# Prologue rework: gain row broadcast through the PE, narrow-weight load and split reorganised, column layout of the small projection changed

A Trainium2 kernel in Tile, reviewed for correctness before it was run.

## The reference

~~~python
import math
import jax, jax.numpy as jnp
from jax import lax
import numpy as np
D_MODEL = 2048
BATCH = 1
SEQ = 1024
DEPTH = 1
CHUNK = 64
Q_BLOCK = 128
GROUP_W = 512
D_MIX = 4 * GROUP_W
EPS = 1e-6
NEG = -1e30
GMLP_BLOCK = 128
A_GROUPS = 4
A_GDIM = GROUP_W // A_GROUPS
B_HEADS = 8
B_HDIM = GROUP_W // B_HEADS
IDX_HEADS = 8
IDX_DIM = 64
TOPK_MAX = 256
T5_BUCKETS = 32
T5_MAX_DIST = 128
C_HEADS = 4
C_NOPE = 128
C_ROPE = 64
C_VDIM = GROUP_W // C_HEADS
C_QK = C_NOPE + C_ROPE
Q_LORA = 384
KV_LORA = 128
ROPE_BASE = 10000.0
D_HEADS = 8
D_HDIM = GROUP_W // D_HEADS
D_LEFT_CHUNKS = 8
D_BAND = (D_LEFT_CHUNKS + 1) * CHUNK
REL_CLIP = 128
IN_SIZES = (
    GROUP_W, GROUP_W, GROUP_W,
    GROUP_W, B_HDIM, B_HDIM, IDX_HEADS * IDX_DIM, IDX_DIM, IDX_HEADS, GROUP_W,
    Q_LORA, KV_LORA, C_ROPE, GROUP_W,
    GROUP_W, GROUP_W, GROUP_W, GROUP_W,
)
IN_COLS = sum(IN_SIZES)
kernel_name = "chunk_causal_hybrid_head_groups"
def rms_norm(x, g):
    xf = x.astype(jnp.float32)
    y = xf * lax.rsqrt(jnp.mean(xf * xf, axis=-1, keepdims=True) + EPS)
    return (y * g.astype(jnp.float32)).astype(x.dtype)
def softmax_f32(s):
    return jax.nn.softmax(s.astype(jnp.float32), axis=-1)
def split_cols(h, sizes):
    out, o = [], 0
    for n in sizes:
        out.append(h[..., o:o + n])
        o += n
    return out
def to_blocks(a, size):
    b, s = a.shape[0], a.shape[1]
    return a.reshape(b, s // size, size, *a.shape[2:]).swapaxes(0, 1)
def from_blocks(o):
    nb, b, size = o.shape[0], o.shape[1], o.shape[2]
    return o.swapaxes(0, 1).reshape(b, nb * size, -1)
def gmlp_mixer(u, v, v_gain, w_s, b_s):
    bsz, s, _ = u.shape
    nb = s // GMLP_BLOCK
    u = jax.nn.gelu(u)
    v = rms_norm(jax.nn.gelu(v), v_gain)
    pos_chunk = jnp.arange(GMLP_BLOCK) // CHUNK
    mask = pos_chunk[None, :] <= pos_chunk[:, None]
    w = jnp.where(mask[None], w_s, 0.0)
    vb = v.reshape(bsz, nb, GMLP_BLOCK, A_GROUPS, A_GDIM)
    sg = jnp.einsum('gij,bnjgc->bnigc', w, vb) + b_s.T[None, None, :, :, None]
    return u * sg.reshape(bsz, s, GROUP_W)
def t5_bucket(rel):
    nb = T5_BUCKETS // 2
    max_exact = nb // 2
    ret = jnp.where(rel > 0, nb, 0)
    n = jnp.abs(rel)
    nf = jnp.maximum(n, 1).astype(jnp.float32)
    large = max_exact + (jnp.log(nf / max_exact) / math.log(T5_MAX_DIST / max_exact)
                         * (nb - max_exact)).astype(jnp.int32)
    large = jnp.minimum(large, nb - 1)
    return ret + jnp.where(n < max_exact, n, large)
def dsa_mixer(q, k, v, iq, ik, iw, q_gain, k_gain, t5_bias):
    bsz, s, _ = q.shape
    topk = min(TOPK_MAX, s // 4)
    q = rms_norm(q.reshape(bsz, s, B_HEADS, B_HDIM), q_gain)
    k = rms_norm(k, k_gain)
    iq = iq.reshape(bsz, s, IDX_HEADS, IDX_DIM)
    key_chunk = jnp.arange(s) // CHUNK
    starts = jnp.arange(s // Q_BLOCK) * Q_BLOCK
    def block(args):
        qb, iqb, iwb, start = args
        qpos = start + jnp.arange(Q_BLOCK)
        qchunk = qpos // CHUNK
        adm = key_chunk[None, :] <= qchunk[:, None]
        logits = jnp.einsum('bthd,bsd->bths', iqb, ik).astype(jnp.float32) * (IDX_DIM ** -0.5)
        score = jnp.einsum('bth,bths->bts', iwb.astype(jnp.float32) * (IDX_HEADS ** -0.5),
                           jax.nn.relu(logits))
        score = jnp.where(adm[None], score, -jnp.inf)
        _, idx = lax.top_k(score, topk)
        valid = (idx // CHUNK) <= qchunk[None, :, None]
        ks = jax.vmap(lambda a, i: a[i])(k, idx)
        vs = jax.vmap(lambda a, i: a[i])(v, idx)
        sc = jnp.einsum('bthd,btkd->bhtk', qb, ks).astype(jnp.float32) * (B_HDIM ** -0.5)
        bias = t5_bias[t5_bucket(idx - qpos[None, :, None])]
        sc = jnp.where(valid[:, None], sc + bias.transpose(0, 3, 1, 2).astype(jnp.float32), NEG)
        p = softmax_f32(sc).astype(vs.dtype)
        return jnp.einsum('bhtk,btkd->bthd', p, vs)
    out = lax.map(block, (to_blocks(q, Q_BLOCK), to_blocks(iq, Q_BLOCK),
                          to_blocks(iw, Q_BLOCK), starts))
    return from_blocks(out)
def rope_tables(s):
    inv = ROPE_BASE ** (-jnp.arange(0, C_ROPE, 2, dtype=jnp.float32) / C_ROPE)
    ang = jnp.arange(s, dtype=jnp.float32)[:, None] * inv[None, :]
    return jnp.cos(ang), jnp.sin(ang)
def apply_rope(x, cos, sin):
    x1, x2 = jnp.split(x.astype(jnp.float32), 2, axis=-1)
    c, s_ = cos[None, :, None], sin[None, :, None]
    return jnp.concatenate([x1 * c - x2 * s_, x1 * s_ + x2 * c], axis=-1).astype(x.dtype)
def mla_mixer(cq, ckv, krope, qa_gain, kva_gain, w_qb, w_kvb, q_gain, k_gain):
    bsz, s, _ = cq.shape
    cq = rms_norm(cq, qa_gain)
    ckv = rms_norm(ckv, kva_gain)
    q = (cq @ w_qb).reshape(bsz, s, C_HEADS, C_QK)
    kv = (ckv @ w_kvb).reshape(bsz, s, C_HEADS, C_NOPE + C_VDIM)
    k_nope, v = kv[..., :C_NOPE], kv[..., C_NOPE:]
    k = jnp.concatenate([k_nope, jnp.broadcast_to(krope[:, :, None], (bsz, s, C_HEADS, C_ROPE))], axis=-1)
    q = rms_norm(q, q_gain)
    k = rms_norm(k, k_gain)
    cos, sin = rope_tables(s)
    q = jnp.concatenate([q[..., :C_NOPE], apply_rope(q[..., C_NOPE:], cos, sin)], axis=-1)
    k = jnp.concatenate([k[..., :C_NOPE], apply_rope(k[..., C_NOPE:], cos, sin)], axis=-1)
    key_chunk = jnp.arange(s) // CHUNK
    starts = jnp.arange(s // Q_BLOCK) * Q_BLOCK
    def block(args):
        qb, start = args
        qchunk = (start + jnp.arange(Q_BLOCK)) // CHUNK
        mask = key_chunk[None, :] <= qchunk[:, None]
        sc = jnp.einsum('bthd,bshd->bhts', qb, k).astype(jnp.float32) * (C_QK ** -0.5)
        sc = jnp.where(mask[None, None], sc, NEG)
        p = softmax_f32(sc).astype(v.dtype)
        return jnp.einsum('bhts,bshd->bthd', p, v)
    out = lax.map(block, (to_blocks(q, Q_BLOCK), starts))
    return from_blocks(out)
def band_mixer(q, k, v, q_gain, k_gain, rel_bias):
    bsz, s, _ = q.shape
    nc = s // CHUNK
    q = rms_norm(q.reshape(bsz, s, D_HEADS, D_HDIM), q_gain)
    k = rms_norm(k.reshape(bsz, s, D_HEADS, D_HDIM), k_gain)
    v = v.reshape(bsz, s, D_HEADS, D_HDIM)
    pad = D_LEFT_CHUNKS * CHUNK
    kp = jnp.pad(k, ((0, 0), (pad, 0), (0, 0), (0, 0)))
    vp = jnp.pad(v, ((0, 0), (pad, 0), (0, 0), (0, 0)))
    i = jnp.arange(CHUNK)
    j = jnp.arange(D_BAND)
    dist = (pad + i)[:, None] - j[None, :]
    bias = rel_bias[jnp.clip(dist, -REL_CLIP, REL_CLIP) + REL_CLIP].transpose(2, 0, 1)
    bias = bias.astype(jnp.float32)
    def chunk(args):
        qb, c = args
        kb = lax.dynamic_slice_in_dim(kp, c * CHUNK, D_BAND, axis=1)
        vb = lax.dynamic_slice_in_dim(vp, c * CHUNK, D_BAND, axis=1)
        valid = j >= (D_LEFT_CHUNKS - c) * CHUNK
        sc = jnp.einsum('bthd,bshd->bhts', qb, kb).astype(jnp.float32) * (D_HDIM ** -0.5) + bias[None]
        sc = jnp.where(valid[None, None, None], sc, NEG)
        p = softmax_f32(sc).astype(vb.dtype)
        return jnp.einsum('bhts,bshd->bthd', p, vb)
    out = lax.map(chunk, (to_blocks(q, CHUNK), jnp.arange(nc)))
    return from_blocks(out)
def setup_inputs(seed: int = 0) -> dict:
    key = jax.random.key(seed)
    ks = jax.random.split(key, 19)
    def nrm(k, shape, scale):
        return scale * jax.random.normal(k, shape, jnp.float32)
    def gain(k, shape):
        return 1.0 + 0.05 * jax.random.normal(k, shape, jnp.float32)
    return {
        "x": nrm(ks[0], (BATCH, SEQ, D_MODEL), 1.0),
        "t5_bias": nrm(ks[1], (T5_BUCKETS, B_HEADS), 0.5),
        "norm_g": gain(ks[2], (DEPTH, D_MODEL)),
        "w_in": nrm(ks[3], (DEPTH, D_MODEL, IN_COLS), D_MODEL ** -0.5),
        "a_v_gain": gain(ks[4], (DEPTH, GROUP_W)),
        "a_ws": nrm(ks[5], (DEPTH, A_GROUPS, GMLP_BLOCK, GMLP_BLOCK), GMLP_BLOCK ** -0.5),
        "a_bs": 1.0 + nrm(ks[6], (DEPTH, A_GROUPS, GMLP_BLOCK), 0.1),
        "b_q_gain": gain(ks[7], (DEPTH, B_HDIM)),
        "b_k_gain": gain(ks[8], (DEPTH, B_HDIM)),
        "c_qa_gain": gain(ks[9], (DEPTH, Q_LORA)),
        "c_kva_gain": gain(ks[10], (DEPTH, KV_LORA)),
        "c_w_qb": nrm(ks[11], (DEPTH, Q_LORA, C_HEADS * C_QK), Q_LORA ** -0.5),
        "c_w_kvb": nrm(ks[12], (DEPTH, KV_LORA, C_HEADS * (C_NOPE + C_VDIM)), KV_LORA ** -0.5),
        "c_q_gain": gain(ks[13], (DEPTH, C_QK)),
        "c_k_gain": gain(ks[14], (DEPTH, C_QK)),
        "d_q_gain": gain(ks[15], (DEPTH, D_HDIM)),
        "d_k_gain": gain(ks[16], (DEPTH, D_HDIM)),
        "d_rel_bias": nrm(ks[17], (DEPTH, 2 * REL_CLIP + 1, D_HEADS), 0.5),
        "w_out": nrm(ks[18], (DEPTH, D_MIX, D_MODEL), D_MIX ** -0.5),
    }
def reference(x, t5_bias, norm_g, w_in, a_v_gain, a_ws, a_bs, b_q_gain, b_k_gain,
              c_qa_gain, c_kva_gain, c_w_qb, c_w_kvb, c_q_gain, c_k_gain,
              d_q_gain, d_k_gain, d_rel_bias, w_out):
    for l in range(DEPTH):
        h = rms_norm(x, norm_g[l]) @ w_in[l]
        (a_u, a_v, a_z,
         b_q, b_k, b_v, b_iq, b_ik, b_iw, b_z,
         c_q, c_kv, c_kr, c_z,
         d_q, d_k, d_v, d_z) = split_cols(h, IN_SIZES)
        y_a = gmlp_mixer(a_u, a_v, a_v_gain[l], a_ws[l], a_bs[l]) * jax.nn.silu(a_z)
        y_b = dsa_mixer(b_q, b_k, b_v, b_iq, b_ik, b_iw, b_q_gain[l], b_k_gain[l], t5_bias) * jax.nn.silu(b_z)
        y_c = mla_mixer(c_q, c_kv, c_kr, c_qa_gain[l], c_kva_gain[l], c_w_qb[l], c_w_kvb[l],
                        c_q_gain[l], c_k_gain[l]) * jax.nn.silu(c_z)
        y_d = band_mixer(d_q, d_k, d_v, d_q_gain[l], d_k_gain[l], d_rel_bias[l]) * jax.nn.silu(d_z)
        x = x + jnp.concatenate([y_a, y_b, y_c, y_d], axis=-1) @ w_out[l]
    return x
_first_inputs = setup_inputs
def setup_inputs(seed=0):
    import zlib
    import numpy as np
    out = dict(_first_inputs(seed))
    spreads = {}
    factors = {'t5_bias': 3.892,
     'a_v_gain': 7.295,
     'a_bs': 2.94,
     'b_q_gain': 8.0,
     'b_k_gain': 8.0,
     'c_qa_gain': 8.0,
     'c_kva_gain': 8.0,
     'c_q_gain': 8.0,
     'c_k_gain': 8.0,
     'd_q_gain': 8.0,
     'd_k_gain': 8.0,
     'd_rel_bias': 4.221}
    for name, (base, spread) in spreads.items():
        noise = np.random.default_rng([zlib.crc32(name.encode()), seed]).standard_normal(out[name].shape)
        drawn = base * np.exp(spread * noise) if base else spread * noise
        out[name] = __import__('jax').numpy.asarray(drawn.astype(out[name].dtype))
    for name, factor in factors.items():
        out[name] = (out[name] * factor).astype(out[name].dtype)
    return out
_narrow_inputs = setup_inputs
def setup_inputs(seed=0):
    out = dict(_narrow_inputs(seed))
    wider = {'t5_bias': 4.19, 'a_v_gain': 3.13, 'a_bs': 3.13, 'd_rel_bias': 3.47}
    for name, times in wider.items():
        mean = out[name].mean()
        out[name] = (mean + times * (out[name] - mean)).astype(out[name].dtype)
    return out
_drawn_inputs = setup_inputs
def setup_inputs(seed=0):
    import zlib
    import numpy as np
    out = dict(_drawn_inputs(seed))
    spreads = {}
    factors = {}
    for name, (base, spread) in spreads.items():
        noise = np.random.default_rng([zlib.crc32(name.encode()), seed]).standard_normal(out[name].shape)
        drawn = base * np.exp(spread * noise) if base else spread * noise
        out[name] = __import__('jax').numpy.asarray(drawn.astype(out[name].dtype))
    for name, factor in factors.items():
        out[name] = (out[name] * factor).astype(out[name].dtype)
    return out
~~~

## The kernel before

This version passed the check below.

Parts that the change does not touch are left out, as marked.

~~~python
import math
from contextlib import ExitStack
import numpy as np
import concourse.bass as bass
import concourse.tile as tile
from concourse import mybir
F32 = mybir.dt.float32
F32R = mybir.dt.float32r
BF16 = mybir.dt.bfloat16
I32 = mybir.dt.int32
AF = mybir.ActivationFunctionType
ALU = mybir.AluOpType
AX = mybir.AxisListType
PSUM = bass.MemoryType.PSUM
P = 128
SEQ = 1024
DM = 2048
KT = DM // P
NB = SEQ // P
EPS = 1e-6
NEG = -1e30
LOW = -3e38
TOPK = 256.0
A_U, A_V, A_Z = 0, 512, 1024
B_Q, B_K, B_IQ, B_IK, B_Z = 1536, 2048, 2176, 2688, 2760
C_Q, C_KR, C_Z = 3272, 3784, 3848
D_Q, D_K, D_V, D_Z = 4360, 4872, 5384, 5896
GA, GB, GC, GD = 0, 512, 1024, 1536
SW = 264
def shape_constants():
# ... lines 31 to 45 left out
    return {"c_t5": t5, "c_band": band, "c_rope": rope, "c_ident": np.eye(P, dtype=f)}
def row_bc(ap, n, off=0):
    return bass.AP(ap.tensor, ap.offset + off, [[0, P], [1, n]])
class Driver:
# ... lines 50 to 63 left out
    def step(self, th):
# ... lines 65 to 68 left out
        if callable(r):
            th[2] = r
        else:
            th[0] = self.t + (r or 0.0)
        return True
    def pump(self):
        if self.busy:
            return
        self.busy = True
        moved = True
        while moved:
            moved = False
            for th in list(self.threads):
                if self.ready(th):
                    if not self.step(th):
                        self.threads.remove(th)
                    moved = True
                    break
        self.busy = False
# ... lines 88 to 92 left out
    def window(self, gens, n):
        gens = iter(gens)
        active, more = [], True
        while True:
            while more and len(active) < n:
                g = next(gens, None)
                if g is None:
                    more = False
                else:
                    active.append([self.t, g, None])
            if not active:
# ... lines 104 to 110 left out
def build(tc, i, out, dbg=None):
    nc = tc.nc
    V, A, T, G, S = nc.vector, nc.scalar, nc.tensor, nc.gpsimd, nc.sync
    ctx = ExitStack()
    pool = lambda name, **kw: tc.tile_pool(name=name, bufs=kw.pop("bufs", 1), **kw)
    hi_prio = tc.high_priority
    drv = Driver()
    done = set()
    x_d, w_in, w_out = i["x"], i["w_in"], i["w_out"]
    dr = {}
    def dram(name, shape):
# ... lines 122 to 135 left out
    bv_d = dram("bv_d", [SEQ, 64])
    kr_d = dram("kr_d", [SEQ, 64])
    t5_d = dram("t5_d", [8, 384])
    bd_d = dram("bd_d", [8, 384])
    t5_r = dram("t5_r", [8, P, 384])
    bd_r = dram("bd_r", [8, P, 384])
    pt_d = dram("pt_d", [SEQ, DM])
    tp = ctx.enter_context(pool("tp", side="right"))
    cp = ctx.enter_context(pool("cp"))
    sp = ctx.enter_context(pool("sp"))
    wp = ctx.enter_context(pool("wp"))
    pp = ctx.enter_context(pool("pp", space=PSUM))
    pa = ctx.enter_context(pool("pa", space=PSUM))
    def bank():
        return pa.tile([P, 512], F32, tag="sc", name="sc", bufs=3)
# ... lines 151 to 157 left out
    def obank():
        return pa.tile([P, 512], F32, tag="po", name="po", bufs=1)
    ident = cp.tile([P, P], F32, name="ident")
    S.dma_start(ident, i["c_ident"])
    iw = cp.tile([P, NB, 8], F32, name="iw")
    def tok(ap, c0, n, m=None):
        v = ap.rearrange("(b p) c -> p b c", p=P)[:, :, c0:c0 + n]
        return v if m is None else v[:, 2 * m:2 * m + 2, :]
    def mm(o, l, r, start, stop):
        n = r.free_size()
        drv.t += n * 1.67e-3 if r.dtype == F32 else max(0.107, n * (0.42e-3 if n >= 256 else 1.67e-3))
        T.matmul(o, l, r, start=start, stop=stop, skip_group_check=True)
    def tr(o, t):
        drv.t += 0.109
        T.transpose(o, t, ident)
    def rsqrt(dst, a, t, V=nc.vector):
        V.tensor_scalar(dst.bitcast(I32), a.bitcast(I32), -0.5, float(0x5F3759DF), op0=ALU.mult, op1=ALU.add)
        for _ in range(3):
            V.tensor_tensor(t, dst, dst, op=ALU.mult)
            if V is G:
                V.tensor_tensor(t, t, a, op=ALU.mult)
                V.tensor_scalar(t, t, -0.5, 1.5, op0=ALU.mult, op1=ALU.add)
                V.tensor_tensor(dst, dst, t, op=ALU.mult)
            else:
                V.scalar_tensor_tensor(t, t, -0.5, a, op0=ALU.mult, op1=ALU.mult)
                V.scalar_tensor_tensor(dst, t, 1.5, dst, op0=ALU.add, op1=ALU.mult)
    def rms_scale(sums, m, d, eps=EPS, eng=None):
        V = eng or nc.vector
        a = sp.tile([P, m], F32, tag="rsa", name="rsa", bufs=2)
        t = sp.tile([P, m], F32, tag="rst", name="rst", bufs=2)
        r = sp.tile([P, m], F32, tag="rsr", name="rsr", bufs=2)
# ... lines 189 to 191 left out
    def norm_heads(dst, src, sq, m, d, gain):
        ss = sp.tile([P, m], F32, tag="nss", name="nss", bufs=2)
        A.activation(sq, src, AF.Square)
        V.tensor_reduce(ss, sq, axis=AX.X, op=ALU.add)
        r = rms_scale(ss, m, d)
        V.tensor_tensor(dst, src, r.unsqueeze(2).to_broadcast([P, m, d]), op=ALU.mult)
        V.tensor_tensor(dst, dst, gain[:, None, :].to_broadcast([P, m, d]), op=ALU.mult)
    def split(hi, lo, src):
        A.copy(hi, src)
        V.tensor_tensor(lo, src, hi.bitcast(F32), op=ALU.subtract)
    def stack(st, ps):
        split(st[0:64], st[64:128], ps[0:64])
    def stack2(a, b, ps):
        stack(a, ps)
        split(b[64:128], b[0:64], ps[64:128])
    def split_half(hi, lo, ps, a=0):
        r = slice(64 * a, 64 * a + 64)
        split(hi[r], lo[r], ps[r])
    def double(*ts, a=0):
        for t in ts:
            S.dma_start(t[64 - 64 * a:128 - 64 * a].bitcast(F32), t[64 * a:64 * a + 64].bitcast(F32))
    def bias_tables(t):
        jobs = ((i["d_rel_bias"], "c_band", bd_d, 257, 0, 0), (i["t5_bias"], "c_t5", t5_d, 32, 1176, 1568))
        for src, cname, dst, rows, at, o in jobs:
            for n, k0 in enumerate(range(0, rows, P)):
                kn = min(P, rows - k0)
                S.dma_start(t[:kn, at + 392 * n:at + 392 * n + 8], src[k0:k0 + kn])
                S.dma_start(t[:kn, at + 392 * n + 8:at + 392 * n + 392], i[cname][k0:k0 + kn])
        yield
        for src, cname, dst, rows, at, o in jobs:
            ps = bank()
            for n, k0 in enumerate(range(0, rows, P)):
                kn, c = min(P, rows - k0), at + 392 * n
                mm(ps[:8, :384], t[:kn, c:c + 8], t[:kn, c + 8:c + 392], n == 0, k0 + P >= rows)
            A.copy(t[0:8, o:o + 384], ps[:8, :384])
            S.dma_start(dst, t[0:8, o:o + 384])
        yield
    def big(tag, name):
        return tp.tile([P, 4, 512], F32R, tag=tag, name=name, bufs=8)
    xh = [[big("th", "xh") for _ in range(2)] for _ in range(4)]
    xl = [[big("tl", "xl") for _ in range(2)] for _ in range(4)]
    def xtok(t, kk, b):
        return t[kk // 4][b // 4][:, kk % 4, (b % 4) * P:(b % 4 + 1) * P]
    sopool = pool("so", side="right")
    so = sopool.__enter__().tile([P, NB, SW], F32, name="so")
    with pool("pr") as pr:
        swh = pr.tile([P, KT, SW], F32R, name="swh")
        swl = pr.tile([P, KT, SW], F32R, name="swl")
        gb = pr.tile([P, KT, P], F32, name="gb")
        iwr = pr.tile([P, KT, 8], F32, name="iwr")
        def load_sw(k):
            tag, n, ty = (("wr", 2, F32), ("wh", 3, F32R), ("wl", 3, F32R))[k // 2 % 3]
            raw = wp.tile([P, 2, 256], ty, tag=tag, name="sw", bufs=n).bitcast(F32)
            rows = w_in[k * P:(k + 2) * P]
            for c0, n, o in ((B_K, 128, 0), (B_IK, 64, 128), (C_KR, 64, 192)):
                S.dma_start(raw[:, :, o:o + n], rows[:, c0:c0 + n].rearrange("(k p) c -> p k c", p=P))
            return raw
        def split_sw(k, raw):
            hi = swh[:, k:k + 2, 0:256]
            A.copy(hi, raw)
            (V if k in (10, 14) else G).tensor_tensor(swl[:, k:k + 2, 0:256], raw, hi.bitcast(F32), op=ALU.subtract)
        banks = {}
        def small(b, k0=0, k1=KT):
            if k0 == 0:
                banks[b] = pp.tile([P, 512], F32, tag="pp", name="pp", bufs=4)
            po = banks[b]
            for k in range(k0, k1):
                lh, ll = xtok(xh, k, b), xtok(xl, k, b)
                mm(po[:, :SW], lh, swh[:, k], k == 0, False)
                mm(po[:, :SW], lh, swl[:, k], False, False)
                mm(po[:, :SW], ll, swh[:, k], False, k == KT - 1)
            if k1 == KT:
                A.copy(so[:, b], po[:, :SW])
        def load(b):
            xt = pr.tile([P, KT, P], F32, tag="xt", name="xt", bufs=3)
            for q in range(4):
                S.dma_start(xt[:, 4 * q:4 * q + 4],
                            x_d[b * P:(b + 1) * P, q * 512:(q + 1) * 512].rearrange("p (k c) -> p k c", k=4))
            return [xt[:, 4 * q:4 * q + 4] for q in range(4)]
        def sums(x4):
            ss = sp.tile([P, 4], F32, tag="xss", name="xss", bufs=2)
            s1 = sp.tile([P, 1], F32, tag="xs1", name="xs1", bufs=2)
            for q in range(4):
                junk = so[:, NB - 1, 0:256].bitcast(BF16).rearrange("p (k c) -> p k c", k=4)
                A.activation(junk, x4[q], AF.Square, accum_out=ss[:, q:q + 1])
            return x4, ss, s1
        def scale(x4, ss, s1, eng=G):
            V.tensor_reduce(s1, ss, axis=AX.X, op=ALU.add)
            with hi_prio():
                r = rms_scale(s1, 1, DM, eng=eng)
            for q in range(4):
                V.scalar_tensor_tensor(x4[q], x4[q], r[:, 0:1], gb[:, 4 * q:4 * q + 4], op0=ALU.mult, op1=ALU.mult)
            return x4
        def flip(b, x4):
            for q in range(4):
                ps = bank() if q else obank()
                for j in range(4):
                    tr(ps[:, j * P:(j + 1) * P], x4[q][:, j])
                bs = slice((b % 4) * P, (b % 4 + 1) * P)
                split(xh[q][b // 4][:, :, bs], xl[q][b // 4][:, :, bs], ps.rearrange("p (j c) -> p j c", j=4))
        xs = [load(0)]
        S.dma_start(gb, row_bc(i["norm_g"], DM).rearrange("p (k c) -> p k c", k=KT))
        xs.append(load(1))
        S.dma_start(iwr, w_in[:, B_IK + 64:B_IK + 72].rearrange("(k p) c -> p k c", p=P))
        raws = [load_sw(k) for k in range(0, 8, 2)]
        xs.append(load(2))
        raws += [load_sw(k) for k in range(8, KT, 2)]
        guard = tc.manual_schedule(engines={mybir.EngineType.PE, mybir.EngineType.Activation})
        guard.__enter__()
        n0 = sums(xs[0])
        scale(*n0, V)
        n1 = sums(xs[1])
        split(swh[:, :, 256:264], swl[:, :, 256:264], iwr)
        jobs = {0: [], 1: [(0, 0, 8), (1, 0, 8)], 2: [(0, 8, KT), (1, 8, KT)]}
        for b in range(NB):
            flip(b, xs[b])
            if b + 3 < NB:
                xs.append(load(b + 3))
            if b == 0:
                scale(*n1, V)
                for k in range(0, 8, 2):
                    split_sw(k, raws[k // 2])
            if b == 1:
                for k in range(8, KT, 2):
                    split_sw(k, raws[k // 2])
            if b + 2 < NB:
                scale(*sums(xs[b + 2]))
            for j in jobs.get(b, [(b - 1, 0, KT)]):
                small(*j)
        guard.__exit__(None, None, None)
        job = bias_tables(pr.tile([P, KT, P], F32, tag="xt", name="xt", bufs=3).rearrange("p k c -> p (k c)"))
        next(job)
        next(job)
        small(NB - 1)
    cp = ctx.enter_context(pool("cq"))
    hctx, yctx = ExitStack(), ExitStack()
    hp = hctx.enter_context(pool("hp"))
    def edge_mask(pl, n, rows, c0):
        m = pl.tile([P, n], F32, name="em")
        G.memset(m, 0.0)
        G.memset(m[rows, c0:c0 + 64], NEG)
        return m
    def gain_tile(pl, src, d, name, scale=None, off=0):
        t = pl.tile([P, d], F32, name=name)
        S.dma_start(t, row_bc(src, d, off))
        if scale is not None:
            V.tensor_scalar(t, t, scale, None, op0=ALU.mult)
# ... lines 339 to 342 left out
    def load_w(k, c0):
        early = c0 == B_IQ and k < 4
        with (ExitStack() if early else hi_prio()):
            raw = wp.tile([P, 2, 256], F32, tag="wr", name="wr", bufs=2)
            S.dma_start(raw, w_in[k * P:(k + 2) * P, c0:c0 + 256].rearrange("(k p) c -> p k c", p=P))
            hi = wp.tile([P, 2, 256], F32R, tag="wh", name="wh", bufs=3)
            lo = wp.tile([P, 2, 256], F32R, tag="wl", name="wl", bufs=3)
            A.copy(hi, raw)
            G.tensor_tensor(lo, raw, hi.bitcast(F32), op=ALU.subtract)
        return hi, lo
    def banks4():
        return [pp.tile([P, 512], F32, tag="pp", name="pp", bufs=4) for _ in range(4)]
    def project(c0, evac):
        pss = banks4()
        for k in range(0, KT, 2):
            wh, wl = load_w(k, c0)
            turns = [(kq, b) for kq in range(2) for b in range(NB)]
            if k in (0, KT - 2):
                turns.sort(key=lambda v: (v[1] // 2, v[0], v[1]))
            for kq, b in turns:
# ... lines 363 to 366 left out
                mm(o, h, wl[:, kq], False, False)
                mm(o, l, wh[:, kq], False, kk == KT - 1 and b % 2 == 1)
                if b % 2:
                    drv.pump()
        for m in range(4):
            evac(m, pss[m].rearrange("p (b c) -> p b c", b=2))
    def project_t(c0, evac, before=None):
        pss = banks4()
        for k in range(0, KT, 2):
            wh, wl = load_w(k, c0)
            turns = [(kq, j, hf) for kq in range(2) for j in range(2) for hf in range(2)]
            if k in (0, KT - 2):
                turns.sort(key=lambda v: (v[1], v[2], v[0]))
            for kq, j, hf in turns:
                kk = k + kq
                o = pss[2 * j + hf]
                cs = slice(j * P, (j + 1) * P)
                h, l = xh[kk // 4][hf][:, kk % 4], xl[kk // 4][hf][:, kk % 4]
                mm(o, wh[:, kq, cs], h, kk == 0, False)
                mm(o, wh[:, kq, cs], l, False, False)
                mm(o, wl[:, kq, cs], h, False, kk == KT - 1)
                drv.pump()
        if before is not None:
# ... lines 390 to 393 left out
    def htile():
        return hp.tile([P, 512], F32, tag="hs", name="hs", bufs=5)
    def ttile():
        return hp.tile([P, 512], F32, tag="ht", name="ht", bufs=1)
    pair = lambda t: t.rearrange("p (b c) -> p b c", b=2)
    def stage(m, ps):
        h = pair(htile())
        with hi_prio():
            A.copy(h, ps)
        return h
    def project_gate(c0, g0):
# ... lines 405 to 413 left out
    def project_heads(c0, dst, gain):
        for c in range(2):
            def evac(m, ps):
                h = stage(m, ps)
                if gain is not None:
                    q = pair(ttile())
                    f = lambda t: t.rearrange("p b (h d) -> p (b h) d", d=64)
                    norm_heads(f(h), f(h), f(q), 8, 64, gain)
                S.dma_start(tok(dst, 256 * c, 256, m), h)
            project(c0 + 256 * c, evac)
    def duo(pl, src, c0, n, bufs=1):
        t = pl.tile([P, NB, P], F32, tag="duo", name="duo", bufs=bufs)[:, :, 0:n]
        S.dma_start(t, tok(src, c0, n))
        return t
    def turn(t, f, lat=2.6):
        for hf in range(2):
            ps = yield from abank(lat)
            for j in range(4):
                v = t[:, 4 * hf + j]
                tr(ps[:v.shape[-1], j * P:(j + 1) * P], v)
            f(slice(512 * hf, 512 * hf + 512), ps)
    def softmax(sS, s_lo, pieces, score, add):
        mx = sp.tile([P, 4], F32, tag="mx", name="mx", bufs=6)
        nm = sp.tile([P, 2], F32, tag="nm", name="nm", bufs=6)
        for n, (s0, w) in enumerate(pieces):
            ps = yield from abank(1.4 + 1.1e-3 * w)
            score(ps[:, :w], s0, w)
            V.tensor_tensor_reduce(sS[:, s0 - s_lo:s0 - s_lo + w], ps[:, :w], add(s0, w), 1.0, LOW,
                                   op0=ALU.add, op1=ALU.max, accum_out=mx[:, n:n + 1])
        V.tensor_reduce(nm[:, 0:1], mx[:, :len(pieces)], axis=AX.X, op=ALU.max, negate=True)
        tot = pieces[-1][0] + pieces[-1][1] - s_lo
        den = sp.tile([P, 2], F32, tag="den", name="den", bufs=6)
# ... lines 446 to 448 left out
    def cut(w):
        return [w] if w <= 512 else [(w // 2 + 127) // P * P, w - (w // 2 + 127) // P * P]
    def runs(s0, end, near):
        out_ = []
# ... lines 453 to 459 left out
    def skew(pl, src, h):
        g = pl.tile([P, 256], F32, tag="gs", name="gs", bufs=2)
        S.dma_start(g, bass.AP(src.tensor, src.offset + h * P * 384 + 127, [[383, P], [1, 256]]))
        G.memset(g[0:64, 192:256], NEG)
        return g
    def vsplit(pl, v, bufs):
        vs = pl.tile([P, NB, P], F32R, tag="vs", name="vs", bufs=bufs)
        split(vs[:, :, 0:64], vs[:, :, 64:128], v)
        return vs
    def flow(pl, idx, groups, vs, state, fresh):
        yield lambda: state["turned"] == idx
        n, pend = 0, []
        while n < len(groups) or pend:
            if n < len(groups) and state["pend"] < 2:
# ... lines 474 to 477 left out
                ph = pl.tile([P, 512], F32R, tag="ph", name="ph", bufs=2)
                plo = pl.tile([P, 512], F32R, tag="pl", name="pl", bufs=2)
                full = []
                for a, (s, ins, c0) in enumerate(part):
                    for slot, src in enumerate(ins):
                        c = 256 * a + P * slot
                        if src is None:
                            for t in (ph, plo):
                                G.memset(t[:, c:c + P].bitcast(F32), 0.0)
                        else:
                            tr(ps[:, c:c + P], src)
                            full.append(c)
                cs = slice(full[0], full[-1] + P)
                split(ph[:, cs], plo[:, cs], ps[:, cs])
                state["pend"] += 1
                last = max(drv.t + 2.2, pend[-1][0] + 0.9 if pend else 0.0)
                pend.append((last, part, ph, plo))
                n += 2
# ... lines 496 to 507 left out
            if fresh:
                state["po"], state["first"], fresh = obank(), True, False
            for a, (s, ins, c0) in enumerate(part):
                o = state["po"][:, c0:c0 + 256]
                mm(o, vs[:, s], ph[:, 256 * a:256 * a + 256], state["first"], False)
                state["first"] = False
                mm(o, vs[:, s], plo[:, 256 * a:256 * a + 256], False, False)
            state["pend"] -= 1
    def gate(pl, row, c0, n):
        z = pl.tile([P, n], F32, tag="z", name="z", bufs=1)
        S.dma_start(z, sz_d[row:row + P, c0:c0 + n])
        return z
    SOFF = {b: sum(P * (c + 1) for c in range(2, b)) for b in range(2, NB + 1)}
    ipool, ikpool, iqpool = pool("ip"), pool("ikk"), pool("iq")
    ip = ipool.__enter__()
    score = ip.tile([P, SOFF[NB]], F32, name="score")
    ik = ikpool.__enter__()
    ikh = ik.tile([P, SEQ], F32R, name="ikh")
    ikl = ik.tile([P, SEQ], F32R, name="ikl")
    with pool("ik") as kp:
        V.tensor_scalar(iw, so[:, :, 256:264], float(8 ** -0.5) * 0.125, None, op0=ALU.mult)
        for _ in turn(so[:, :, 128:192], lambda s, ps: split_half(ikh[:, s], ikl[:, s], ps)):
            pass
        double(ikh, ikl)
        bk_gain = gain_tile(kp, i["b_k_gain"], 64, "bk_gain")
        kn = kp.tile([P, NB, 64], F32, name="kn")
        kq = kp.tile([P, NB, 64], F32, name="kq")
        norm_heads(kn, so[:, :, 0:64], kq, NB, 64, bk_gain)
        S.dma_start(tok(kn_d, 0, 64), kn)
        S.dma_start(tok(bv_d, 0, 64), so[:, :, 64:128])
        S.dma_start(tok(kr_d, 0, 64), so[:, :, 192:256])
    sopool.__exit__(None, None, None)
    for src, dst in ((t5_d, t5_r), (bd_d, bd_r)):
        S.dma_start(dst, bass.AP(src.tensor, src.offset, [[384, 8], [0, P], [1, 384]]))
    iqp = iqpool.__enter__()
    iq_tiles = {}
    def project_iq():
        for c in range(2):
            def evac(j, hf, ps):
                if j == hf == 0:
                    drv.until(lambda: c == 0 or "idx0" in done)
                    for hh in range(4):
                        iq_tiles[4 * c + hh] = iqp.tile([P, SEQ], F32R, tag="iqs", name="iqs", bufs=4)
                s = slice(512 * hf, 512 * hf + 512)
                a, b_ = iq_tiles[4 * c + 2 * j], iq_tiles[4 * c + 2 * j + 1]
                with hi_prio():
                    split(a[0:64, s], a[64:128, s], ps[0:64])
                    split(b_[64:128, s], b_[0:64, s], ps[64:128])
            project_t(B_IQ + 256 * c, evac)
            done.add(("iq", c))
    def index_thread():
        for c in range(2):
            yield lambda: ("iq", c) in done
            yield 3.0
            for b in range(2, NB):
                for hh in range(4):
                    hd = 4 * c + hh
                    s0 = 0
                    for w in cut(P * (b + 1)):
                        ps = yield from abank(1.6)
                        q = iq_tiles[hd][:, b * P:(b + 1) * P]
                        mm(ps[:, :w], q, ikh[:, s0:s0 + w], True, False)
                        mm(ps[:, :w], q, ikl[:, s0:s0 + w], False, True)
                        rl = iqp.tile([P, 512], F32, tag="rl", name="rl", bufs=3)
                        A.activation(rl[:, :w], ps[:, :w], AF.Relu)
                        sc = score[:, SOFF[b] + s0:SOFF[b] + s0 + w]
                        if hd == 0:
                            V.tensor_scalar(sc, rl[:, :w], iw[:, b, hd:hd + 1], None, op0=ALU.mult)
                        else:
                            V.scalar_tensor_tensor(sc, rl[:, :w], iw[:, b, hd:hd + 1], sc, op0=ALU.mult, op1=ALU.add)
                        s0 += w
            done.add("idx%d" % c)
    def topk(ip, maskb):
# ... lines 581 to 583 left out
        cnt = ip.tile([P, nq], F32, name="cnt")
        mi = ip.tile([P, nq], I32, name="mi")
        R = ip.tile([P, nq], I32, name="R")
        cand = ip.tile([P, nq], I32, name="cand")
        need = ip.tile([P, nq], F32, name="need")
        t1 = ip.tile([P, SEQ], BF16, name="t1")
        e1 = ip.tile([P, SEQ], BF16, name="e1")
        cum = ip.tile([P, SEQ], F32, name="cum")
        tq = ip.tile([P, SEQ], BF16, name="tq")
# ... lines 593 to 627 left out
    def b_attention(ap, maskb):
        kkh = ap.tile([P, SEQ], F32R, name="kkh")
        kkl = ap.tile([P, SEQ], F32R, name="kkl")
# ... lines 631 to 636 left out
        def unit(idx, hp_, b):
            yield lambda: hp_ in heads and state["scored"] == idx and state["turned"] >= idx - 1
            gs, qs = heads[hp_]
            W = P * (b + 1)
            near = min(W, 256)
            sS = []
            for a in range(2):
                sS.append(ap.tile([P, SEQ], F32, tag="sS", name="sS", bufs=4))
                if b >= 2:
                    gm = ap.tile([P, 256], F32, tag="gm", name="gm", bufs=2)
                    G.tensor_tensor(gm, gs[a], maskb[:, SOFF[b + 1] - 256:SOFF[b + 1]], op=ALU.add)
                else:
                    gm = gs[a]
                def score_(ps, s0, w):
                    q = qs[a][:, b * P:(b + 1) * P]
                    mm(ps, q, kkh[:, s0:s0 + w], True, False)
                    mm(ps, q, kkl[:, s0:s0 + w], False, True)
                def add_(s0, w):
                    return gm[:, 256 - w:] if s0 + w == W else maskb[:, SOFF[b] + s0:SOFF[b] + s0 + w]
                yield from softmax(sS[a], 0, runs(0, W, near), score_, add_)
            state["scored"] += 1
# ... lines 658 to 660 left out
            if b % 2:
# ... lines 662 to 664 left out
                t = ap.tile([P, 512], F32, tag="yt", name="yt", bufs=1)[0:64]
                y = ap.tile([P, 256], F32, tag="y", name="y", bufs=1)
                state["free"] = drv.t + 2.8
                f = lambda v, a: v.rearrange("p (b h c) -> p b h c", b=2, h=2)[:, :, a]
                with hi_prio():
                    A.copy(t, po[64:128])
                    for a in range(2):
                        V.tensor_tensor(y[64 * a:64 * a + 64].rearrange("p (b c) -> p b c", b=2),
# ... lines 673 to 677 left out
        def setup(hp_):
            nat = duo(ap, qb_d, P * hp_, P)
            gs = [skew(ap, t5_r, 2 * hp_ + a) for a in range(2)]
            yield 3.5 if hp_ else 10.0
            yield lambda: state["scored"] >= 8 * hp_
            qs = [ap.tile([P, SEQ], F32R, tag="qs", name="qs", bufs=2) for _ in range(2)]
# ... lines 684 to 693 left out
    def d_attention(ap):
        state = {"n": 0, "scored": 0, "turned": 0, "pend": 0, "free": 0.0}
        cm = edge_mask(ap, 384, slice(64, 128), 0)
        heads, vals = {}, {}
        def unit(idx, h, m):
# ... lines 699 to 702 left out
            for b in blocks:
                t = ap.tile([P, 640], F32, tag="sS", name="sS", bufs=4)
                lo, end = P * max(0, b - 4), P * (b + 1)
                near = min(end, 256)
                def score_(ps, s0, w):
                    q = qs[:, b * P:(b + 1) * P]
                    mm(ps, q, kh[:, s0:s0 + w], True, False)
                    mm(ps, q, kl[:, s0:s0 + w], False, True)
                def add_(s0, w):
                    if s0 + w == end:
                        return g[:, 256 - w:]
                    return cm[:, 0:w] if b >= 4 else cm[:, 64:64 + w]
                yield from softmax(t, lo, runs(lo, end, near), score_, add_)
                sS.append(t)
# ... lines 717 to 720 left out
            for s in range(lows[0], blocks[1] + 1):
                ins = [t[:, (s - lo) * P:(s - lo + 1) * P] if lo <= s <= b else None
                       for t, lo, b in zip(sS, lows, blocks)]
                groups.append((s, ins, 256 * (m % 2)))
            yield lambda: h in vals
            yield from flow(ap, idx, groups, vals[h], state, m % 2 == 0)
            if m % 2:
# ... lines 728 to 730 left out
                z = ap.tile([P, 512], F32, tag="z", name="z", bufs=1)
                S.dma_start(z[r0:r0 + 64], sz_d[row:row + 64, c0:c0 + 512])
                t = ap.tile([P, 512], F32, tag="yt", name="yt", bufs=1)[0:64]
                y = ap.tile([P, 512], F32, tag="y", name="y", bufs=1)
                state["free"] = drv.t + 2.8
                with hi_prio():
                    A.copy(t, po[64:128])
                    V.tensor_tensor(y[r0:r0 + 64], po[0:64], t, op=ALU.add)
                V.tensor_tensor(y[r0:r0 + 64], y[r0:r0 + 64], z[r0:r0 + 64], op=ALU.mult)
                S.dma_start(y_d[row:row + 64, c0:c0 + 512], y[r0:r0 + 64])
            state["n"] += 1
        def setup(hp_):
# ... lines 743 to 746 left out
            kh = [ap.tile([P, SEQ], F32R, tag="kh", name="kh", bufs=2) for _ in range(2)]
            kl = [ap.tile([P, SEQ], F32R, tag="kl", name="kl", bufs=2) for _ in range(2)]
# ... lines 749 to 756 left out
            qs = [ap.tile([P, SEQ], F32R, tag="qs", name="qs", bufs=2) for _ in range(2)]
# ... lines 758 to 772 left out
    def lora():
        with pool("lw") as lp, ExitStack() as lctx:
            rope = lp.tile([P, NB, 64], F32, name="rope")
            S.dma_start(rope, i["c_rope"].rearrange("(b p) c -> p b c", p=P))
            lg = lp.tile([P, 4], F32, name="lg")
            S.dma_start(lg[:, 0:3], i["c_qa_gain"].rearrange("o (k p) -> p (o k)", p=P))
            S.dma_start(lg[:, 3:4], i["c_kva_gain"].rearrange("o p -> p o"))
            qkg = lp.tile([P, 2, 192], F32, name="qkg")
            S.dma_start(qkg[:, 0], row_bc(i["c_q_gain"], 192))
            S.dma_start(qkg[:, 1], row_bc(i["c_k_gain"], 192))
            V.tensor_scalar(qkg[:, 0], qkg[:, 0], float(192 ** -0.5), None, op0=ALU.mult)
            qwh = lp.tile([P, 3, 768], F32R, name="qwh")
            qwl = lp.tile([P, 3, 768], F32R, name="qwl")
            kwh = lp.tile([P, 1024], F32R, name="kwh")
            kwl = lp.tile([P, 1024], F32R, name="kwl")
            with pool("lr") as lr:
                for k in range(4):
                    raw = lr.tile([P, 1024], F32, tag="lraw", name="lraw", bufs=2)
                    if k < 3:
                        S.dma_start(raw[:, :768], i["c_w_qb"][k * P:(k + 1) * P])
                        V.tensor_scalar(raw[:, :768], raw[:, :768], lg[:, k:k + 1], None, op0=ALU.mult)
                        split(qwh[:, k], qwl[:, k], raw[:, :768])
                    else:
                        S.dma_start(raw, i["c_w_kvb"])
                        V.tensor_scalar(raw, raw, lg[:, 3:4], None, op0=ALU.mult)
                        split(kwh, kwl, raw)
                    yield 2.0
            lp = lctx.enter_context(pool("lp"))
            got, ready = set(), {}
            def pre(b):
                yield lambda: len(got) + 2 > b
                rows = slice(b * P, (b + 1) * P)
                cn = lp.tile([P, 512], F32, tag="cn", name="cn", bufs=2)
                S.dma_start(cn, cl_d[rows])
                ss = sp.tile([P, 2], F32, tag="xss", name="xss", bufs=2)
                junk = ttile()
# ... lines 809 to 818 left out
                ch = lp.tile([P, 4, P], F32R, tag="ch", name="ch", bufs=2)
                cl = lp.tile([P, 4, P], F32R, tag="cl", name="cl", bufs=2)
                split(ch, cl, ps.rearrange("p (j c) -> p j c", j=4))
                yield 4.0
                ready[b] = (ch, cl)
            def main(b):
                yield lambda: b in ready and len(got) == b
                if b:
                    yield 8.0
                rows = slice(b * P, (b + 1) * P)
                ch, cl = ready[b]
                qk = lp.tile([P, 8, 192], F32, tag="qk", name="qk", bufs=2)
                S.dma_start(qk[:, 4, 128:192], kr_d[rows])
                vs = lp.tile([P, 4, P], F32, tag="vs", name="vs", bufs=1)
                for n in range(2):
                    ps = yield from abank(6.0)
                    cs = slice(384 * n, 384 * n + 384)
                    for k in range(3):
                        mm(ps[:, :384], ch[:, k], qwh[:, k, cs], k == 0, False)
# ... lines 838 to 852 left out
                sq = lp.tile([P, 4, 192], F32, tag="sq", name="sq", bufs=1)
                s8 = sp.tile([P, 8], F32, tag="nss", name="nss", bufs=2)
# ... lines 855 to 867 left out
                t4 = lp.tile([P, 256], F32, tag="t4", name="t4", bufs=1).rearrange("p (h d) -> p h d", d=32)
# ... lines 869 to 879 left out
    def c_attention(ap):
        state = {"n": 0, "scored": 0, "turned": 0, "pend": 0, "free": 0.0}
        cm = edge_mask(ap, 576, slice(0, 64), 512)
        def nat(col):
            t = ap.tile([P, NB, 192], F32, tag="nat", name="nat", bufs=1)
            S.dma_start(t, tok(qk_d, col, 192))
            return t
        def big1(name):
            return ap.tile([P, SEQ], F32R, tag=name, name=name, bufs=1)
        def unit(idx, h, b):
            yield lambda: h in heads and state["scored"] == idx and state["turned"] >= idx - 2
            qnh, qnl, qrs, knh, knl, krh, krl, v = heads[h]
            W = P * (b + 1)
            sS = ap.tile([P, SEQ], F32, tag="sS", name="sS", bufs=3)
# ... lines 894 to 907 left out
            while t0 <= b or pend:
                if t0 <= b and state["pend"] < 2:
# ... lines 910 to 913 left out
                    pT = ap.tile([P, 512], F32, tag="pT", name="pT", bufs=2)
# ... lines 915 to 937 left out
            if b % 4 == 3:
# ... lines 939 to 941 left out
                y = ap.tile([P, 512], F32, tag="y", name="y", bufs=1)
# ... lines 943 to 946 left out
        def setup(h):
# ... lines 948 to 960 left out
            v = ap.tile([P, NB, P], F32, tag="v", name="v", bufs=1)
# ... lines 962 to 971 left out
    def a_mix(ap):
        vg = ap.tile([P, 512], F32, name="vg")
        S.dma_start(vg, row_bc(i["a_v_gain"], 512))
        bs = ap.tile([P, 512], F32, name="bs")
        S.dma_start(bs, row_bc(i["a_bs"], 512))
        ws = ap.tile([P, 4, P], F32, name="ws")
        S.dma_start(ws, i["a_ws"].rearrange("g i j -> i g j"))
        wT = ap.tile([P, 4, P], F32, name="wT")
# ... lines 980 to 986 left out
        def unit(b):
            rows = slice(b * P, (b + 1) * P)
            vt, ut = (ap.tile([P, 512], F32, tag=n, name=n, bufs=3) for n in ("vt", "ut"))
# ... lines 990 to 992 left out
            ss = sp.tile([P, 2], F32, tag="xss", name="xss", bufs=2)
            junk = ap.tile([P, 512], BF16, tag="junk", name="junk")
# ... lines 995 to 1001 left out
            t = ap.tile([P, 512], F32, tag="gt", name="gt", bufs=2)
# ... lines 1003 to 1006 left out
    def mixers():
# ... lines 1008 to 1011 left out
        maskb = mpool.__enter__().tile([P, SOFF[NB]], BF16, name="maskb")
# ... lines 1013 to 1073 left out
    for c in range(2):
        def evac(j, hf, ps):
            r0, cs = 256 * c + P * j, slice(512 * hf, 512 * hf + 512)
            t = yp.tile([P, 512], F32, tag="ug", name="ug", bufs=4)
# ... lines 1078 to 1092 left out
    slots = {}
    def split_y(kt, at, src):
        split(slots[kt][at[0]][0][:, at[1]], slots[kt][at[0]][1][:, at[1]], src)
    def load_y(g, kt):
        t = op.tile([P, SEQ], F32, tag="ys", name="ys", bufs=3)
# ... lines 1098 to 1121 left out
    def load_wo(g, h, c0):
        t = op.tile([P, 2, 512], F32, tag="wo", name="wo", bufs=6)
# ... lines 1124 to 1126 left out
    def split_w(src):
        hi = wp.tile([P, 2, 256], F32R, tag="wh", name="wh", bufs=3)
        lo = wp.tile([P, 2, 256], F32R, tag="wl", name="wl", bufs=3)
# ... lines 1130 to 1146 left out
    def out_unit(g1, g2, c0, src, dst, rp):
# ... lines 1148 to 1151 left out
        for jp in range(2):
            for t in range(2):
                res[t, jp] = rp.tile([P, 2, 512], F32, tag="xr", name="xr", bufs=4)
                S.dma_start(res[t, jp], src[rows_of(t, jp), cs].rearrange("(j p) c -> p j c", p=P))
        ws = {}
        with hi_prio():
            ws["b11"] = [split_w(b11) for b11, _ in ks1]
            t2 = []
            for (b11, b12), (_, b22) in zip(ks1, ks2):
                t2.append(op.tile([P, 2, 256], F32, tag="t2", name="t2", bufs=2))
# ... lines 1162 to 1173 left out
        X, Y = ([pp.tile([P, 512], F32, tag="pp", name="pp", bufs=4) for _ in range(2)] for _ in range(2))
        Z = [bank() for _ in range(2)]
# ... lines 1176 to 1181 left out
        for jp in range(2):
            p1 = rp.tile([P, 512], F32, tag="p1", name="p1", bufs=2)
# ... lines 1184 to 1215 left out
_SHAPES = {
# ... lines 1217 to 1225 left out
def kernel(**inputs):
# ... lines 1227 to 1232 left out
    for name, a in given.items():
        arrays[f"in_{name}"] = a
        aps[name] = nc.dram_tensor(f"in_{name}", a.shape, mybir.dt.from_np(a.dtype), kind="ExternalInput").ap()
    out = nc.dram_tensor("out_0", (SEQ, DM), F32, kind="ExternalOutput").ap()
# ... lines 1237 to 1240 left out
~~~

## The change

The change shortens the start of the kernel. Instead of a DMA that replicates `norm_g` over 128 partitions, it loads the gain as four rows of 512 and broadcasts them with four one-hot fp32 matmuls into `gb`, borrowing the still unused `so` tile for the operands. The separate strided load of the eight index-weight columns goes away: they now come with the adjacent `B_IK` columns as one 72-wide slice, while the rope key columns get a small tile of their own. With the weights issued earlier, the first splits and the first half of `small(0)` move ahead.

~~~diff
--- before.py
+++ after.py
@@ -237,20 +237,21 @@
     with pool("pr") as pr:
         swh = pr.tile([P, KT, SW], F32R, name="swh")
         swl = pr.tile([P, KT, SW], F32R, name="swl")
         gb = pr.tile([P, KT, P], F32, name="gb")
-        iwr = pr.tile([P, KT, 8], F32, name="iwr")
         def load_sw(k):
             tag, n, ty = (("wr", 2, F32), ("wh", 3, F32R), ("wl", 3, F32R))[k // 2 % 3]
             raw = wp.tile([P, 2, 256], ty, tag=tag, name="sw", bufs=n).bitcast(F32)
             rows = w_in[k * P:(k + 2) * P]
-            for c0, n, o in ((B_K, 128, 0), (B_IK, 64, 128), (C_KR, 64, 192)):
-                S.dma_start(raw[:, :, o:o + n], rows[:, c0:c0 + n].rearrange("(k p) c -> p k c", p=P))
-            return raw
+            rkr = pr.tile([P, 2, 64], F32, tag="kr", name="kr", bufs=7)
+            for t, c0, n in ((raw[:, :, 0:128], B_K, 128), (raw[:, :, 128:200], B_IK, 72), (rkr, C_KR, 64)):
+                S.dma_start(t, rows[:, c0:c0 + n].rearrange("(k p) c -> p k c", p=P))
+            return raw[:, :, 0:200], rkr
         def split_sw(k, raw):
-            hi = swh[:, k:k + 2, 0:256]
-            A.copy(hi, raw)
-            (V if k in (10, 14) else G).tensor_tensor(swl[:, k:k + 2, 0:256], raw, hi.bitcast(F32), op=ALU.subtract)
+            for src, c in zip(raw, (slice(0, 200), slice(200, SW))):
+                hi = swh[:, k:k + 2, c]
+                A.copy(hi, src)
+                (V if k in (10, 14) else G).tensor_tensor(swl[:, k:k + 2, c], src, hi.bitcast(F32), op=ALU.subtract)
         banks = {}
         def small(b, k0=0, k1=KT):
             if k0 == 0:
                 banks[b] = pp.tile([P, 512], F32, tag="pp", name="pp", bufs=4)
@@ -288,30 +289,35 @@
                 for j in range(4):
                     tr(ps[:, j * P:(j + 1) * P], x4[q][:, j])
                 bs = slice((b % 4) * P, (b % 4 + 1) * P)
                 split(xh[q][b // 4][:, :, bs], xl[q][b // 4][:, :, bs], ps.rearrange("p (j c) -> p j c", j=4))
+        flat = so.rearrange("p b c -> p (b c)")
+        rows4, pick = flat[0:4, 0:512], flat[0:4, 512:1024].rearrange("p (q c) -> p q c", q=4)
+        S.dma_start(rows4, i["norm_g"].rearrange("o (q c) -> (o q) c", q=4))
         xs = [load(0)]
-        S.dma_start(gb, row_bc(i["norm_g"], DM).rearrange("p (k c) -> p k c", k=KT))
+        raws = [load_sw(k) for k in range(0, 8, 2)]
         xs.append(load(1))
-        S.dma_start(iwr, w_in[:, B_IK + 64:B_IK + 72].rearrange("(k p) c -> p k c", p=P))
-        raws = [load_sw(k) for k in range(0, 8, 2)]
+        raws += [load_sw(k) for k in range(8, KT, 2)]
         xs.append(load(2))
-        raws += [load_sw(k) for k in range(8, KT, 2)]
         guard = tc.manual_schedule(engines={mybir.EngineType.PE, mybir.EngineType.Activation})
         guard.__enter__()
+        V.tensor_copy(pick, ident[0:4, 0:4].unsqueeze(2).to_broadcast([4, 4, P]))
+        for q in range(4):
+            ps = pp.tile([P, 512], F32, tag="pp", name="pp", bufs=4)
+            mm(ps, pick[:, q], rows4, True, True)
+            V.tensor_copy(gb[:, 4 * q:4 * q + 4], ps.rearrange("p (k c) -> p k c", k=4))
         n0 = sums(xs[0])
+        for k in range(0, 8, 2):
+            split_sw(k, raws[k // 2])
         scale(*n0, V)
         n1 = sums(xs[1])
-        split(swh[:, :, 256:264], swl[:, :, 256:264], iwr)
-        jobs = {0: [], 1: [(0, 0, 8), (1, 0, 8)], 2: [(0, 8, KT), (1, 8, KT)]}
+        jobs = {0: [(0, 0, 8)], 1: [(1, 0, 8)], 2: [(0, 8, KT), (1, 8, KT)]}
         for b in range(NB):
             flip(b, xs[b])
             if b + 3 < NB:
                 xs.append(load(b + 3))
             if b == 0:
                 scale(*n1, V)
-                for k in range(0, 8, 2):
-                    split_sw(k, raws[k // 2])
             if b == 1:
                 for k in range(8, KT, 2):
                     split_sw(k, raws[k // 2])
             if b + 2 < NB:
@@ -524,9 +530,9 @@
     ik = ikpool.__enter__()
     ikh = ik.tile([P, SEQ], F32R, name="ikh")
     ikl = ik.tile([P, SEQ], F32R, name="ikl")
     with pool("ik") as kp:
-        V.tensor_scalar(iw, so[:, :, 256:264], float(8 ** -0.5) * 0.125, None, op0=ALU.mult)
+        V.tensor_scalar(iw, so[:, :, 192:200], float(8 ** -0.5) * 0.125, None, op0=ALU.mult)
         for _ in turn(so[:, :, 128:192], lambda s, ps: split_half(ikh[:, s], ikl[:, s], ps)):
             pass
         double(ikh, ikl)
         bk_gain = gain_tile(kp, i["b_k_gain"], 64, "bk_gain")
@@ -534,9 +540,9 @@
         kq = kp.tile([P, NB, 64], F32, name="kq")
         norm_heads(kn, so[:, :, 0:64], kq, NB, 64, bk_gain)
         S.dma_start(tok(kn_d, 0, 64), kn)
         S.dma_start(tok(bv_d, 0, 64), so[:, :, 64:128])
-        S.dma_start(tok(kr_d, 0, 64), so[:, :, 192:256])
+        S.dma_start(tok(kr_d, 0, 64), so[:, :, 200:264])
     sopool.__exit__(None, None, None)
     for src, dst in ((t5_d, t5_r), (bd_d, bd_r)):
         S.dma_start(dst, bass.AP(src.tensor, src.offset, [[384, 8], [0, P], [1, 384]]))
     iqp = iqpool.__enter__()
~~~

## The check

The check is the build for the chip, then a run in the instruction-level simulator with its race detector on. The run must end, and the outputs must be finite and agree with the reference within bounds. The ways it can end:

A. it passes
B. a data race: two accesses to the same memory (SBUF, PSUM or DRAM) that nothing orders, a PSUM bank conflict among them
C. a semaphore race: a wait that different increments can meet, or an increment or clear that is not ordered with a wait and can change what the wait sees
D. deadlock or hang: instructions wait on each other for ever, whether the build finds the cycle, the simulator stops, or the run times out
E. NaN or inf turns up in an output or on the way
F. wrong values: finite, but they differ from the reference by more than the check allows
G. a read of memory that was never written or still holds another tile's data, or an access out of bounds
H. the build refuses the kernel: no space, an operand or instruction that the hardware rules do not allow, or a check of the builder such as low-precision accumulation
I. the chip stops the program with an error

## The review, before the run

**Space in SBUF.** This place deserves the least trust. Per partition during `pr`:
- `tp` holds 16 tiles of 8192 B, which is 131072.
- `so` is 8448, `cp` 768, `sp` about 960 and `wp` 16384.
- `pr` was 16896·2 + 8192 + 512 + 24576 = 67072.

That is 224704 B before the change. The new tag `kr` adds 7·512 = 3584 and `iwr` gives back 512, so the total becomes about 227776 of 229376 physical bytes.

The earlier version already exceeded the usual 208 KiB, so the usual DMA scratch carveout cannot be in force here. No visible line issues a DMA from GpSimd. A remaining reserve above about 1600 B would break the build, and the lines that set it are not shown. The attention phases appear to come near 227 KB too, which suggests that the room exists.

**Gain broadcast.** `pick[k,q,m] = ident[k,q]`, so `mm(ps, pick[:, q], rows4, True, True)` puts row q on every partition. `gb[:, 4*q:4*q+4]` then covers gains 512q to 512q+511, which matches `x4[q]`. K is 4, M is 128 and N is 512, so the output is exactly one bank. The bias tables already run fp32 matmuls with K as small as 1. Multiplying by 1.0 and adding zeros keeps the gain. For the four rows of `rows4`, `"o (q c) -> (o q) c"` needs a leading dim of one; `c_qa_gain` is handled in the same form.

**Borrowed `so` bytes.** `rows4` and `pick` use flat columns 0 to 1023 of partitions 0–3, which belong to blocks 0–3. `junk` lies in block 7, columns 1848 to 2103, so the two are disjoint. The first `A.copy(so[:, b], ...)` comes in the b=2 trip. It is a tracked write-after-read on the same tile behind the four matmuls. Every `so[:, b]` is fully rewritten before it is read.

**PSUM.** The four gain tiles take the four `pp` slots. `banks[0]` and `banks[1]` reuse them after the DVE copies, which wait only on the PE. The two open accumulation groups stay in separate banks. The total is still 4 `pp` + 3 `sc` + 1 `po`.

**Slots and deadlock.** The `wr` tag is used by load indices 0, 3 and 6 with two slots, so index 6 waits for `split_sw(0)`. `kr` has seven slots for eight tiles, so index 7 also waits for `split_sw(0)`. That split needs only load index 0, and on Activation it sits after `sums(xs[0])`. `load(1)` precedes the blocked loads. `load(2)` may queue behind them, but its first reader is `sums(xs[2])`, later than the split on Activation. `load(3)` waits for the transposes of `flip(0)`, which need `ident`, `gb` and `xs[0]`. No cycle remains.

**Job order.** `small(0,0,8)` in trip 0 follows `flip(0)` and the splits of k=0..7. `small(1,0,8)` follows `flip(1)`. Both second halves run in trip 2, after the splits of k=8..15 in trip 1. Each block still gets every k once, with one start and one stop.

**Column layout.** `B_IK`+64 = 2752 and `B_Z` = 2760, so 72 columns are exactly the index key plus the index weights. `swh` and `swl` are written on 0:200 and 200:264, all of `SW`. Readers agree: 0:64 key, 64:128 value, 128:192 index key, 192:200 `iw`, 200:264 `kr_d`. The unwritten columns 200:256 of `raw` are excluded by `raw[:, :, 0:200]`.

**Numerics.** The hi/lo splits and the k order of accumulation are unchanged, so this is only a column permutation. `drv.t` gains about 3.4 before any thread starts, and the visible thread times are relative to it.

**Races.** All new accesses go through tiles that Tile tracks, and no semaphore is written by hand.

Chances: A 88, B 1, C 1, D 2, E 0.5, F 2, G 1, H 4, I 0.5.

Forecast: A

## The result

The version passed the check. It also gave the right result on a Trainium2 chip.

## Which parts matter

Each of these was run through the same check:

- the change without its part at lines 246 to 252 (from `for c0, n, o in ((B_K, 128, 0), (B_IK, 64, 128), (C_KR, 64, 192)):`) of the kernel before: read memory that it had not written, or went out of bounds ("RuntimeError: Attempt to read data for sbuf tensor swh_122 (id: 25) accessed memory that's partially uninitialized")
- the change without its part at lines 538 to 538 (from `S.dma_start(tok(kr_d, 0, 64), so[:, :, 192:256])`) of the kernel before: gave wrong values ("output 0 (1, 1024, 2048): relative error 4.741e-01 (under 2e-2 is asked for); farthest at (0, 841, 63): -2.026710033416748 for 10.316964149475098")

## Why

**Column coverage of `swh` and `swl`.** `small` feeds `swh[:, k]` and `swl[:, k]` to the PE over all `SW` = 264 columns. With `iwr` gone, `split_sw` is their only writer, through `zip(raw, (slice(0, 200), slice(200, SW)))`. The widths match: 128 + 72 = 200 from `raw` and 64 from `rkr`.

The run with the old load and split put back left columns 256:264 with no writer. It stopped on "accessed memory that's partially uninitialized" for `swh_122`. That decides that the new split must span the whole width.

**Agreement of the readers.** The eight index-weight columns moved from 256:264 to 192:200, and the rope key columns from 192:256 to 200:264. With only the `kr_d` store left at `so[:, :, 192:256]`, the check saw wrong values, relative error 4.741e-01. That slice holds the eight index-weight columns followed by the first 56 rope columns.

`iw` reads 192:200 in the version that passes. A stale `iw` slice would take rope columns as index weights; that was not run. The 72-wide load is valid because `B_IK` + 72 = 2760, which is `B_Z`.

**The gain broadcast.** `pick[:, q]` is one-hot in row q, so `mm(ps, pick[:, q], rows4, True, True)` copies row q of the gain to all 128 partitions. The copy into `gb[:, 4 * q:4 * q + 4]` matches the quarter that `scale` multiplies with `x4[q]`. A slip in q on either side would scale columns of `x` with another quarter's gain; that was not run.

Each output is 512 fp32 columns, which is one bank by the Trainium skill, "PSUM — Partial Sum Buffer". Each matmul starts and stops its own group.

**Borrowed bytes of `so`.** `rows4` and `pick` use flat columns 0 to 1023 on partitions 0–3, inside blocks 0 to 3. The `junk` of `sums` sits in block 7, from column 1848, so the two never meet. The first `A.copy(so[:, b], po[:, :SW])` belongs to `small(0, 8, KT)` in trip 2. It is ordered behind the gain matmuls as a later write to a tile that Tile tracks. Every block is rewritten before the next pool reads it.

**PSUM slots.** The four gain tiles fill the four `pp` slots. `banks[0]`, opened in trip 0, and `banks[1]`, opened in trip 1, take slots after the Vector copies into `gb`. For data, each of those copies waits only for its own matmul.

**Waits over slots.** In code order, the weight load with index 6 (k = 12) asks for a third `wr` slot, and `kr` asks for an eighth tile at index 7. Both need `split_sw(0)`, which releases the first tiles. That split follows `sums(xs[0])` on Activation, whose order is fixed by the guard, and comes before `n1 = sums(xs[1])`. It therefore depends on `load(0)` and the first weight load, both of which come earlier in the code.

Had the splits stayed in trip 0 behind `sums(xs[1])`, they would also have waited for `load(1)`. `load(1)` is still placed before the blocked loads. Moving both could close a cycle if the Sync queue kept code order; this was not run.

**Space.** The visible tiles add up to about 227776 B per partition in this phase. The build accepted it. The exact margin is not settled.

The evidence does not settle whether the start became faster. It also does not isolate the gain broadcast, the `so` borrowing or the reordered splits, since no run left those parts out.

## On a chip

The chip run gave the right result, so it covers what a simulator pass leaves open here: the fp32 one-hot matmuls preserving the gain closely enough, for which no page promises exactness. It rests on that one result and on `mm(ps, pick[:, q], rows4, True, True)` starting its own group; nothing shown says anything about speed.

## The review in hindsight

The forecast was right. The deciding step was the column layout: the review counted that `swh` and `swl` "are written on 0:200 and 200:264, all of `SW`" and then listed every reader of `so` with its new slice. The two runs with a part left out broke these two facts, one as an unwritten read and one as wrong values.

The slot count for `wr` and `kr`, with the releasing split placed on Activation, closed the deadlock suspicion, given the order that the guard fixes on Activation. The space count put the least trust in a place that lines left out prevented from being closed. Its inference that the usual scratch carveout is not in force, because the earlier version already exceeded 208 KiB, was sound, and the build accepted the new total.

## What to carry to other kernels

When a packed layout is reordered, lay the column ranges written against the full width that a consumer reads, because removing one separate writer can leave a hole, which the simulator here reported as an uninitialised read. Then list every reader of the packed buffer and check its slice against the new offsets: here one stale slice built and ran to the end, and showed only as wrong values. The two checks are separate, since the first says nothing about the second.
